# A change to a kernel

A Trainium2 kernel in Tile for eight cores. Each change is traced through the code before it is run; then its result is given, and at the end why.

## The inputs

From the reference program:

~~~python
D_MODEL = 1024
BATCH = 1
SEQ = 1024
DEPTH = 2
GRID_W = 64
CTX_LEN = 256
BLOCK = 128
RNN_WIDTH = D_MODEL
RNN_HEADS = RNN_WIDTH // 128
RNN_HEAD_DIM = RNN_WIDTH // RNN_HEADS
CONV_W = 4
CONV_LEFT = CONV_W // 2
LRU_C = 8.0
CMLP_WIDTH = D_MODEL // 2
CMLP_GROUPS = 4
CHUNK = 128
HEAD_DIM = 64
C_Q_HEADS = D_MODEL // (2 * HEAD_DIM)
C_KV_HEADS = C_Q_HEADS // 4
D_Q_HEADS = D_MODEL // (2 * HEAD_DIM)
D_KV_HEADS = D_Q_HEADS // 4
WINDOW = 128
ROPE_THETA = 10000.0
NEG_INF = -1e30
FFN_HIDDEN = -(-8 * D_MODEL // (3 * 256)) * 256
EVEN_SPLITS = (RNN_WIDTH, RNN_WIDTH, CMLP_WIDTH, CMLP_WIDTH)
EVEN_IN = sum(EVEN_SPLITS)
EVEN_MIX = RNN_WIDTH + CMLP_WIDTH
Q_SPLITS = (C_Q_HEADS * HEAD_DIM, D_Q_HEADS * HEAD_DIM)
KV_SPLITS = (C_KV_HEADS * HEAD_DIM, C_KV_HEADS * HEAD_DIM, D_KV_HEADS * HEAD_DIM, D_KV_HEADS * HEAD_DIM)
Q_COLS = sum(Q_SPLITS)
ODD_SPLITS = Q_SPLITS + KV_SPLITS
ODD_IN = sum(ODD_SPLITS)
ODD_MIX = Q_COLS
~~~

The reference program's inputs, by name, type and shape, before any split over the cores:

~~~text
x: bfloat16 [1, 1024, 1024]
c: bfloat16 [1, 1024]
ctx: bfloat16 [1, 256, 1024]
c_ctx: bfloat16 [1024]
ada_w: bfloat16 [2, 1024, 6144]
ada_b: bfloat16 [2, 6144]
ln1_g: bfloat16 [2, 1024]
ln1_b: bfloat16 [2, 1024]
ln2_g: bfloat16 [2, 1024]
ln2_b: bfloat16 [2, 1024]
ffn_w_in: bfloat16 [2, 1024, 5632]
ffn_w_out: bfloat16 [2, 2816, 1024]
ev_w_in: bfloat16 [1, 1024, 3072]
ev_w_out: bfloat16 [1, 1536, 1024]
rg_conv_w: bfloat16 [1, 4, 1024]
rg_conv_b: bfloat16 [1, 1024]
rg_gate_w: bfloat16 [1, 2, 2, 8, 128, 128]
rg_gate_b: bfloat16 [1, 2, 2, 1024]
rg_lambda: bfloat16 [1, 2, 1024]
cm_w_s: bfloat16 [1, 4, 128, 128]
cm_b_s: bfloat16 [1, 4, 128]
od_w_in: bfloat16 [1, 1024, 1536]
od_w_out: bfloat16 [1, 1024, 1024]
qn_g: bfloat16 [1, 64]
kn_g: bfloat16 [1, 64]
sink: bfloat16 [1, 8]
~~~

## The kernel

This version passes the check below. Parts that the changes do not touch are left out, as marked.

~~~python
import numpy as np
import ml_dtypes
import concourse.bass as bass
import concourse.tile as tile
from concourse import mybir
from concourse.libnrt import PhysicalAddress, get_dma_mask_from_physical, logical_to_physical_core_id
F32 = mybir.dt.float32
BF = mybir.dt.bfloat16
ACT = mybir.ActivationFunctionType
ALU = mybir.AluOpType
AX = mybir.AxisListType
GROUPS = [list(range(8))]
# ... lines 13 to 16 left out
NF = 22
# ... lines 18 to 25 left out
def _rope_tables():
    nf = 16
    row = np.repeat(np.arange(16, dtype=np.float32), 64)
# ... lines 29 to 33 left out
    st = np.stack([-s, s], axis=2).reshape(1024, 64)
    return np.concatenate([ct, st], axis=1).astype(np.float32)
def kernel(tc, ins, outs):
    nc = tc.nc
    PE, DVE, AC, PO, SP = nc.tensor, nc.vector, nc.scalar, nc.gpsimd, nc.sync
# ... lines 39 to 57 left out
    with stack:
        P = stack.enter_context(tc.sbuf_pool(name="persist", bufs=1))
        W = stack.enter_context(tc.sbuf_pool(name="wts", bufs=8))
        LN = stack.enter_context(tc.sbuf_pool(name="lnr", bufs=4))
        XP = stack.enter_context(tc.sbuf_pool(name="xp", bufs=2))
        Z1 = stack.enter_context(tc.sbuf_pool(name="z1", bufs=1))
        Z = stack.enter_context(tc.sbuf_pool(name="zpool", bufs=1))
        psA = stack.enter_context(tc.psum_pool(name="psA", bufs=4))
        psY = stack.enter_context(tc.psum_pool(name="psY", bufs=2))
        psT = stack.enter_context(tc.psum_pool(name="psT", bufs=2))
        def pa(name="pa"):
            return psA.tile([128, 512], F32, name=name, tag="pa")
        def pt(dt=BF, name="pt"):
            return psT.tile([128, 1024 if dt == BF else 512], dt, name=name, tag="pt")
# ... lines 72 to 78 left out
        SP.dma_start(out=crow[0:8, :], in_=ins["c"][0, :].rearrange("(k p) -> k p", p=128))
        SP.dma_start(out=crow[8:16, :], in_=ins["c_ctx"][:].rearrange("(k p) -> k p", p=128))
        ident = P.tile([128, 128], BF, name="ident")
        AC.dma_start(out=ident[:], in_=ident_d[:, :])
        ada1 = w8([128, 8, 256], "ada1")
        SP.dma_start(out=ada1[:], in_=ada_w[0, :, bass.ds(pid * 256, 256)].rearrange("(k p) c -> p k c", p=128))
# ... lines 85 to 87 left out
        PO.dma_start(out=adab[:, 0:256], in_=ada_b[0:1, bass.ds(pid * 256, 256)])
        prow = P.tile([11, 128], BF, name="prow")
        AC.dma_start(out=prow[9:11, :], in_=ins["rg_lambda"][0])
        SP.dma_start(out=prow[0:4, :], in_=ins["rg_conv_w"][0])
        SP.dma_start(out=prow[4:5, :], in_=ins["rg_conv_b"][:, :])
        PO.dma_start(out=prow[5:9, :], in_=ins["rg_gate_b"][0].rearrange("a b c -> (a b) c"))
        identf = P.tile([16, 16], F32, name="identf")
        PO.dma_start(out=identf[:], in_=identf_d[:, :])
        ones_r = P.tile([1, 128], BF, name="ones_r")
        DVE.memset(ones_r[:], 1.0)
        epst = P.tile([128, 1], F32, name="epst")
        DVE.memset(epst[:], EPS)
        xt_c = w8([128, 2, 1024], "xt_c")
        SP.dma_start(out=xt_c[:], in_=ctx[0].rearrange("(t p) d -> p t d", p=128))
# ... lines 102 to 113 left out
        MAN.enter_context(tc.manual_schedule(engines={mybir.EngineType.PE, mybir.EngineType.Activation, mybir.EngineType.DVE}))
# ... lines 115 to 127 left out
        with tc.collective(replica_groups=GROUPS, shared_outs=[ag1[:]], sems=1) as cc:
            inc = cc.remote_dma_broadcast_einops(ag1[:], arow1[:], remote_sem=cc.sems[0], repeat="R p c -> S (R p) c")
            cc.wait_inc(cc.sems[0], inc, acquire=[ag1[:]])
# ... lines 131 to 136 left out
        after(SP.dma_start(out=gw[:], in_=ins["rg_gate_w"][0, :, :, 0].rearrange("a b i j -> i (a b) j")), ag1_send)
        load_head(1, 0)
        lnrow = P.tile([64, 128], BF, name="lnrow")
        for n, nm in enumerate(("ln1_g", "ln1_b", "ln2_g", "ln2_b")):
# ... lines 141 to 150 left out
        after(SP.dma_start(out=wug[:], in_=evw[0, :, bass.ds(grp * 128 + 2048, 128)].rearrange("(k p) c -> p k c", p=128)), ag1_send)
        ada2 = w8([128, 8, 512], "ada2")
        after(SP.dma_start(out=ada2[:], in_=ada_w[0, :, bass.ds(pid * 512 + 2048, 512)].rearrange("(k p) c -> p k c", p=128)), ag1_send)
# ... lines 154 to 158 left out
        after(PO.dma_start(out=adab[:, 256:768], in_=ada_b[0:1, bass.ds(pid * 512 + 2048, 512)]), ag1_send)
        after(PO.dma_start(out=adab[:, 768:1536], in_=ada_b[1:2, bass.ds(pid * 768, 768)]), ag1_send)
        wsr = P.tile([128, 5, 128], BF, name="wsr")
        after(SP.dma_start(out=wsr[:, 0:4, :], in_=ins["cm_w_s"][0].rearrange("g p q -> p g q")), ag1_send)
        after(SP.dma_start(out=wsr[:, 4:5, :], in_=ins["cm_w_s"][0, bass.ds(grp, 1)].rearrange("g p q -> p g q")), ag1_send)
        bsr = P.tile([1, 5, 128], BF, name="bsr")
        after(SP.dma_start(out=bsr[0:1, 0:4, :], in_=ins["cm_b_s"][0:1]), ag1_send)
        after(SP.dma_start(out=bsr[0:1, 4:5, :], in_=ins["cm_b_s"][0:1, bass.ds(grp, 1)]), ag1_send)
# ... lines 167 to 201 left out
        for t in range(10):
            src = xt_c[:, t, :] if t < 2 else xt_l[(t - 2) // 4][:, (t - 2) % 4, :]
# ... lines 204 to 206 left out
            dst = xT[:, :, t * 128:(t + 1) * 128]
# ... lines 208 to 245 left out
        def ln_rows_c(nm, l):
            t = P.tile([128, 2, 128], BF, name=f"{nm}c_{l}")
            for h in range(2):
                src = ins[nm][l].rearrange("(h q c) -> h q c", h=2, q=4)[h].unsqueeze(1).to_broadcast([4, 32, 128])
# ... lines 250 to 252 left out
        after(PO.dma_start(out=xo[:], in_=x[0, bass.ds(pid * 128, 128), :]), wxs_last)
        co = P.tile([128, 2, 128], BF, name="co")
# ... lines 255 to 257 left out
        after(PO.dma_start(out=smat_t[:], in_=smat_d[:, :]), wxs_last)
        lgc, lbc = ln_rows_c("ln1_g", 0), ln_rows_c("ln1_b", 0)
        lnr = {}
        for nm in ("ln1_g", "ln1_b"):
# ... lines 262 to 267 left out
        for c0, c1 in ((0, 2), (258, 261), (1285, 1286)):
# ... lines 269 to 292 left out
        def ada_row(off, n, wt, now=True):
# ... lines 294 to 343 left out
        with tc.collective(replica_groups=GROUPS, shared_outs=[ag2b[:]], sems=1, stream="s2") as cc:
            inc = cc.remote_dma_broadcast_einops(ag2b[:], arow2[:], remote_sem=cc.sems[0], repeat="R p c -> S (R p) c")
            cc.wait_inc(cc.sems[0], inc, acquire=[ag2b[:]])
# ... lines 347 to 363 left out
        for s, (o, n) in enumerate(SEG):
            AC.activation(gg[:, o:o + n], gps[s][:, 0:n], ACT.Gelu_apprx_tanh, bias=bx[:, 2 + VEC[s]:3 + VEC[s]])
# ... lines 366 to 369 left out
        def vstats(i, src):
            st = M0.tile([128, 6], F32, name=f"vst{i}")
            DVE.bn_stats(st[:], src[:])
            DVE.bn_aggr(mvv[:, i, :], st[:])
        hg = xc
        hs = []
        for d in range(2):
# ... lines 377 to 379 left out
            if d == 0:
                DVE.tensor_tensor_scan(h[:], aa[:], ti[:], 0.0, ALU.mult, ALU.add)
                vstats(1, vcg)
                vstats(0, vg)
                AC.activation(rsv[:], mvv[:, :, 1], ACT.Sqrt, bias=epst[:])
                AC.copy(wsT[:].rearrange("p a b -> p (a b)"), wsps[:, 64:704])
                PO.tensor_tensor(hg[:], h[:], gg[:], ALU.mult)
            else:
                DVE.tensor_tensor_scan(h[:, 0:256][:, ::-1], aa[:, 0:256][:, ::-1], ti[:, 0:256][:, ::-1], 0.0, ALU.mult, ALU.add)
                DVE.tensor_tensor_scan(h[:, 256:1280][:, ::-1], aa[:, 256:1280][:, ::-1], ti[:, 256:1280][:, ::-1], h[:, 0:1], ALU.mult, ALU.add)
            hs.append(h)
        a2i = M0.tile([128, 8, 192], BF, name="a2i")
        DVE.reciprocal(rsv[:], rsv[:])
        vcn = M0.tile([128, 128], BF, name="vcn")
        DVE.tensor_scalar(vcn[:], vcg[:, bass.ds(grp * 128, 128)], mvv[:, 1, 0:1], rsv[:, 1:2], ALU.subtract, ALU.mult)
        mcp = pa("mcp")
# ... lines 396 to 399 left out
        for o, n, c0 in ((256, 1024, 0), (0, 256, 128)):
            DVE.tensor_tensor(a2i[:, :, c0:c0 + n // 8], rec[:, o:o + n].rearrange("p (s c) -> p s c", s=8),
                              hg[:, o:o + n].rearrange("p (s c) -> p s c", s=8), ALU.add)
# ... lines 403 to 406 left out
        with tc.collective(replica_groups=GROUPS, shared_outs=[a2o[:]], sems=1) as cc:
            inc = cc.remote_dma_broadcast_einops(a2o[:], a2i[:], remote_sem=cc.sems[0], rearrange="R p S f -> S p R f")
            cc.wait_inc(cc.sems[0], inc, acquire=[a2o[:]])
            a2a_send = cc.last_trigger
        for nm in ("ln2_g", "ln2_b"):
            lnr[nm], ld = ln_rows(nm, 0, PO)
            after(ld, a2a_send)
        kg = P.tile([128, 64], BF, name="kg")
        after(PO.dma_start(out=kg[:], in_=ins["kn_g"][0:1, :].to_broadcast([128, 64])), a2a_send)
        qg = P.tile([128, 64], BF, name="qg")
        after(PO.dma_start(out=qg[:], in_=ins["qn_g"][0:1, :].to_broadcast([128, 64])), a2a_send)
        rope = P.tile([128, 2, 64], F32, name="rope")
        after(PO.dma_start(out=rope[:], in_=rope_d[bass.ds(pid * 128, 128), :].rearrange("p (a b) -> p a b", a=2)), a2a_send)
        mask = P.tile([128, 3, 128], BF, name="mask")
        after(PO.dma_start(out=mask[:], in_=mask_d[bass.ds(pid, 1)].rearrange("a p t k -> (a p) t k")), a2a_send)
        snk = P.tile([128, 8], BF, name="snk")
        after(PO.dma_start(out=snk[:], in_=ins["sink"][0:1, :].to_broadcast([128, 8])), a2a_send)
# ... lines 424 to 427 left out
        mps = pt(BF)
        for j in range(10):
            PE.transpose(mps[:, j * 16:(j + 1) * 16], ag2b[:, j * 128:(j + 1) * 128], ident[0:16, 0:16])
# ... lines 431 to 435 left out
        def make_ab(key, sh, sc, g, b):
            A = P.tile([128, 8], F32, name=f"A{key}")
            DVE.scalar_tensor_tensor(A[:], sc, 1.0, g, ALU.add, ALU.mult)
            B = P.tile([128, 8], F32, name=f"B{key}")
            DVE.scalar_tensor_tensor(B[:], sc, 1.0, b, ALU.add, ALU.mult)
            DVE.tensor_tensor(B[:], B[:], sh, ALU.add)
            AB[key] = (A, B)
        for v, nm in ((0, "l"), (1, "c")):
            make_ab(f"f0{nm}", m2[:, v, 8:16], m2[:, v, 16:24], lnT[:, 0, 0, :], lnT[:, 1, 0, :])
            make_ab(f"m1{nm}", m3[:, v, 0:8], m3[:, v, 8:16], lnT[:, 2, 0, :], lnT[:, 3, 0, :])
        make_ab("f1l", m3[:, 0, 24:32], m3[:, 0, 32:40], lnT[:, 0, 1, :], lnT[:, 1, 1, :])
        def bcast_cols(name, l, m, ctxv):
            pieces = []
            c0 = m * 1024
            while c0 < (m + 1) * 1024:
                if l == 0:
                    r, o = (c0 - 2048) // 512, (c0 - 2048) % 512
                    n, off = 512 - o, o
                else:
                    r, o = c0 // 768, c0 % 768
                    n, off = 768 - o, 512 + o
                n = min(n, (m + 1) * 1024 - c0, 512 - (c0 - m * 1024) % 512)
                pieces.append((c0 - m * 1024, r, off, n))
                c0 += n
            if not ctxv:
                t = P.tile([128, 1024], BF, name=name)
                for hf in range(2):
                    ps = pa()
                    for (d0, r, off, n) in pieces:
                        if d0 // 512 != hf:
                            continue
                        PE.matmul(ps[:, d0 - hf * 512:d0 - hf * 512 + n], ident[0:16, 2 * r:2 * r + 1].to_broadcast([16, 128]), ag2b[:, off:off + n], start=True, stop=True)
                    (DVE.tensor_copy if name == "g1l0" and hf else AC.copy)(t[:, hf * 512:(hf + 1) * 512], ps[:])
                return t
            t = P.tile([128, 2, 128], BF, name=name)
            ps = pa()
            for (d0, r, off, n) in pieces:
                for s in range(n // 128):
                    c = d0 + s * 128
                    hf, q = c // 512, (c // 128) % 4
                    PE.matmul(ps[32 * q:32 * q + 32, hf * 128:hf * 128 + 128], ident[0:16, 2 * r + 1:2 * r + 2].to_broadcast([16, 32]), ag2b[:, off + s * 128:off + s * 128 + 128], start=True, stop=True,
                              tile_position=(0, 32 * q))
            AC.copy(t[:].rearrange("p a b -> p (a b)"), ps[:, 0:256])
            return t
        g1l0 = bcast_cols("g1l0", 0, 2, False)
        g1c0 = bcast_cols("g1c0", 0, 2, True)
        g2l0 = bcast_cols("g2l0", 0, 5, False)
        mxp = pa("mxp")
        PE.matmul(mxp[:], ones_r[:], bsr[0:1, 0:4, :], start=True, stop=False, skip_group_check=True)
        for g in range(4):
            PE.matmul(mxp[:, g * 128:(g + 1) * 128], vn[:, g * 128:(g + 1) * 128], wsT[:, g, :], start=False, stop=(g == 3), skip_group_check=True)
        gmT = M0.tile([128, 4, 128], BF, name="gmT")
        DVE.tensor_tensor(gmT[:].rearrange("p a b -> p (a b)"), mxp[:], uT[:], ALU.mult)
        MAN.close()
        def z_half(z, st, hf, yps, g, hres, first):
            sl = slice(hf * 512, (hf + 1) * 512)
            t = Z.tile([128, 512], F32, name="zt", tag="zt")
            DVE.tensor_tensor(t[:], yps[:], g[:, sl], ALU.mult)
            if first:
                DVE.scalar_tensor_tensor(z[:, sl], hres[:, sl], ALPHA, t[:], ALU.mult, ALU.add)
# ... lines 496 to 501 stand in the diff
            rs = Z.tile([128, 1], F32, name="rs", tag="rs")
            AC.activation(rs[:], mv[:, 1:2], ACT.Sqrt, bias=epst[:])
            DVE.reciprocal(rs[:], rs[:])
            for hf in range(2):
                sl = slice(hf * 512, (hf + 1) * 512)
                DVE.tensor_scalar(zn[:, sl], z[:, sl], mv[:, 0:1], rs[:], ALU.subtract, ALU.mult)
        def lat_transposed(zn, key, dstT):
            A, B = AB[key]
            ps2 = (pt(), pt())
            for k in range(8):
                PE.transpose(ps2[k // 4][:, (k % 4) * 128:(k % 4 + 1) * 128], zn[:, k * 128:(k + 1) * 128], ident[:])
            for j in range(4):
                for e in range(2):
                    k = 4 * e + j
                    src = ps2[e][:, j * 128:(j + 1) * 128]
                    if e == 0:
                        DVE.tensor_scalar(dstT[:, k, 0:128], src, A[:, k:k + 1], B[:, k:k + 1], ALU.mult, ALU.add)
                    else:
                        AC.activation(dstT[:, k, 0:128], src, ACT.Identity, bias=B[:, k:k + 1], scale=A[:, k:k + 1])
        def residual(zn, gname, bname, l, hres):
            g, b = lnr[gname], lnr[bname]
            PO.tensor_tensor(hres[:], zn[:], g[:], ALU.mult)
            PO.tensor_tensor(hres[:], hres[:], b[:], ALU.add)
            PO.tensor_scalar(hres[:], hres[:], ALPHA, 0.0, ALU.mult, ALU.add)
            if l == 0:
                for nm in (gname, bname):
                    lnr[nm], _ = ln_rows(nm, 1, PO)
        def ctx_ln(yps, g, hres, first, key, dstT, off):
            z = Z.tile([128, 256], F32, name="zc", tag="zc")
            DVE.tensor_tensor(z[:], yps[:, 0:256], g[:].rearrange("p a b -> p (a b)"), ALU.mult)
            hr = hres[:].rearrange("p a b -> p (a b)")
            if first:
                DVE.scalar_tensor_tensor(z[:], hr, ALPHA, z[:], ALU.mult, ALU.add)
            else:
                DVE.tensor_tensor(z[:], hr, z[:], ALU.add)
            st = Z.tile([128, 6], F32, name="cst", tag="cst")
            DVE.bn_stats(st[:], z[:])
# ... lines 539 to 544 stand in the diff
            DVE.tensor_copy(ms[:], sp[:, 0:2])
            vr = Z.tile([128, 1], F32, name="cvr", tag="cvr")
            DVE.tensor_tensor(vr[:], ms[:, 0:1], ms[:, 0:1], ALU.mult)
            DVE.tensor_tensor(vr[:], ms[:, 1:2], vr[:], ALU.subtract)
            AC.activation(vr[:], vr[:], ACT.Sqrt, bias=epst[:])
# ... lines 550 to 563 stand in the diff
            return evo[k // 4][:, k % 4, :]
        x2T = XP.tile([128, 8, 160], BF, name="x2T", tag="x")
        yc = psY.tile([128, 512], F32, name="yc", tag="y")
        yl = [psY.tile([128, 512], F32, name="yl", tag="y")]
        def lat_out(y, hf, ks):
            for k in ks:
                lhs = a2o[:, k, 0:128] if k < 8 else gmT[:, k - 8, :]
                PE.matmul(y[:], lhs, evo_k(k)[:, hf * 512:(hf + 1) * 512], start=(k == 0), stop=(k == 11))
        for k in range(12):
            lhs = a2o[:, k, 128:160] if k < 8 else gcs[:, k - 8, :]
            if k == 8:
                lat_out(yl[0], 0, range(8))
            for hf in range(2):
                for q in range(4):
                    c0 = hf * 512 + q * 128
                    PE.matmul(yc[32 * q:32 * q + 32, hf * 128:(hf + 1) * 128], lhs, evo_k(k)[:, c0:c0 + 128],
                              start=(k == 0 and hf == 0), stop=(k == 11), tile_position=(0, 32 * q), skip_group_check=True)
        zl = Z1.tile([128, 1024], F32, name="zl", tag="z")
        stl = P.tile([128, 2, 6], F32, name="stl")
        for hf in range(2):
            if hf == 0:
                y = yl[0]
                lat_out(y, 0, range(8, 12))
            else:
# ... lines 588 to 594 stand in the diff
        g2l1 = bcast_cols("g2l1", 1, 5, False)
        zn1 = Z1.tile([128, 1024], BF, name="zn1", tag="zn")
        ln_finish(zl, stl, zn1)
        lat_transposed(zn1, "f0l", x2T)
        hres = P.tile([128, 1024], F32, name="hres")
        residual(zn1, "ln1_g", "ln1_b", 0, hres)
        hc = P.tile([128, 2, 128], F32, name="hc")
        hcf = hc[:].rearrange("p a b -> p (a b)")
        PO.tensor_tensor(hcf, znc[:], lgc[:].rearrange("p a b -> p (a b)"), ALU.mult)
        PO.tensor_tensor(hcf, hcf, lbc[:].rearrange("p a b -> p (a b)"), ALU.add)
        PO.tensor_scalar(hcf, hcf, ALPHA, 0.0, ALU.mult, ALU.add)
        MBP.__exit__(None, None, None)
        M0P.__exit__(None, None, None)
        HP = stack.enter_context(tc.sbuf_pool(name="hid", bufs=1))
        SGP = stack.enter_context(tc.sbuf_pool(name="sgp", bufs=3))
        fin, fout = ins["ffn_w_in"], ins["ffn_w_out"]
        def load_ffn(l, sends):
            wi, wo = [], []
            for i in range(11):
                t = w8([128, 8, 512], f"wi{l}")
                for u in range(2):
                    ld = SP.dma_start(out=t[:, :, u * 256:(u + 1) * 256],
                                      in_=fin[l, :, u * 2816 + i * 256:u * 2816 + (i + 1) * 256].rearrange("(k p) c -> p k c", p=128))
                    if 2 * i + u >= sends[0]:
                        after(ld, sends[1])
                    elif sends[2] is not None:
                        after(ld, sends[2])
                wi.append(t)
            for hf in range(2):
                for f0, nf in ((0, 8), (8, 8), (16, 6)):
                    t = w8([128, nf, 512], f"wo{l}")
                    SP.dma_start(out=t[:], in_=fout[l, f0 * 128:(f0 + nf) * 128, hf * 512:(hf + 1) * 512].rearrange("(f p) c -> p f c", p=128))
                    wo.append(t)
            return wi, wo
        def ffn_in(wi, xx, n, hid):
            for i in range(11):
                gp, up = pa("gp"), pa("up")
                for ps, u in ((gp, 0), (up, 1)):
                    for fi in range(2):
                        for k in range(8):
                            c0 = u * 256 + fi * 128
                            PE.matmul(ps[:, fi * n:(fi + 1) * n], wi[i][:, k, c0:c0 + 128], xx[:, k, 0:n], start=(k == 0), stop=(k == 7))
                sg = SGP.tile([128, 320], BF, name="sg", tag="sg")
                AC.activation(sg[:, 0:2 * n], gp[:, 0:2 * n], ACT.Silu)
                DVE.tensor_tensor(hid[:, 2 * i:2 * i + 2, :].rearrange("p a b -> p (a b)"), sg[:, 0:2 * n], up[:, 0:2 * n], ALU.mult)
        def wo_f(wo, hf, f):
            return wo[hf * 3 + f // 8][:, f % 8, :]
        wi0, wo0 = load_ffn(0, (2, a2a_send, ag2_send))
        odi = []
        for i in (2, 0, 1):
            t = w8([128, 8, 512], "odi")
            SP.dma_start(out=t[:], in_=odw[0, :, i * 512:(i + 1) * 512].rearrange("(k p) c -> p k c", p=128))
            odi.append(t)
        wkv, wcq, wdq = odi
        odo = []
        for i in range(2):
            t = w8([128, 4, 1024], "odo")
            SP.dma_start(out=t[:], in_=ins["od_w_out"][0, i * 512:(i + 1) * 512, :].rearrange("(k p) c -> p k c", p=128))
# ... lines 653 to 675 stand in the diff
        KW = AT.tile([128, 2, 3, 128], BF, name="KW")
        QT = AT.tile([128, 2, 8, 128], BF, name="QT")
        PO.memset(KT[64:128], 0.0)
        PO.memset(KT[64:65], 1.0)
        PO.memset(klr[64:128], 0.0)
        PO.memset(klr[64:65], 1.0)
        PO.memset(KW[64:128], 0.0)
        PO.memset(KW[64:65], 1.0)
        PO.memset(QT[64:128], 0.0)
        snkf = AT.tile([128, 8], F32, name="snkf")
        PO.tensor_copy(snkf[:], snk[:])
        def swap16(ap):
            return ap.rearrange("p (a b c) -> p a b c", a=2, b=2)[:, :, ::-1, :]
        tabs = {}
        for nm, g in (("q", qg), ("k", kg)):
            ca = AT.tile([128, 64], F32, name="ca" + nm)
            PO.tensor_tensor(ca[:], rope[:, 0, :], g[:], ALU.mult)
            sa = AT.tile([128, 64], F32, name="sa" + nm)
            gs = AT.tile([128, 64], F32, name="gs" + nm)
            PO.tensor_copy(gs[:].rearrange("p (a b c) -> p a b c", a=2, b=2), swap16(g[:]))
# ... lines 696 to 786 stand in the diff
        VL = AT.tile([128, 8, 4, 65], BF, name="VL")
        with tc.collective(replica_groups=GROUPS, shared_outs=[klr[0:64], VL[:]], sems=2) as cc:
            inc = cc.remote_dma_broadcast_einops(klr[0:64], kls[:], remote_sem=cc.sems[0], repeat="R p a c -> S p R a c")
            cc.wait_inc(cc.sems[0], inc, acquire=[klr[0:64]])
# ... lines 791 to 811 stand in the diff
        O = AT.tile([128, 2, 8, 64], BF, name="O")
        AC.activation(mx[0:1, 0, 0, 0:1], QT[0:1, 0, 7, 127:128], ACT.Exp)
        esk = AT.tile([128, 8], F32, name="esk")
        PT = stack.enter_context(tc.sbuf_pool(name="ptp", bufs=6))
        def max_steps(b, kv):
            steps = []
            for h in range(4 * kv, 4 * kv + 4):
                if b == 1:
                    def win(h=h):
                        ps = pa("smw")
                        PE.matmul(ps[:, 0:384], QT[:, 1, h, :], KW[:, kv, :, :], start=True, stop=False)
                        PE.matmul(ps[:, 0:384], ident[:], mask[:], start=False, stop=True)
                        DVE.reduce_max(mx[:, 1, h, 0:1], ps[:, 0:384], AX.X)
                    def cx(h=h):
                        ps = pa("smc")
                        PE.matmul(ps[:, 0:256], QT[:, 1, h, :], KT[:, 2 + kv, 0:256], start=True, stop=True)
                        DVE.reduce_max(mx[:, 1, h, 1:2], ps[:, 0:256], AX.X)
                    steps += [win, cx]
                else:
                    for t in range(3):
                        def gl(h=h, t=t):
                            ps = pa("smg")
                            n = 256 if t == 0 else 512
                            keys = KT[:, kv, :] if t == 0 else klr[:, 4 * t - 4:4 * t, kv, :]
                            PE.matmul(ps[:, 0:n], QT[:, 0, h, :], keys, start=True, stop=True)
                            DVE.reduce_max(mx[:, 0, h, t:t + 1], ps[:, 0:n], AX.X)
                        steps.append(gl)
            def fin():
                hsl = slice(4 * kv, 4 * kv + 4)
                DVE.reduce_max(nm_[:, b, hsl], mx[:, b, hsl], AX.X, negate=True)
                if b == 1:
                    DVE.tensor_tensor(esk[:, hsl], snkf[:, hsl], nm_[:, 1, hsl], ALU.add)
                    AC.activation(esk[:, hsl], esk[:, hsl], ACT.Exp)
                rp = pt(F32, "rp")
                for h in range(4):
                    PE.matmul(rp[64:65, h * 128:(h + 1) * 128], nm_[:, b, 4 * kv + h:4 * kv + h + 1], ident[:], start=True, stop=True, tile_position=(0, 64))
                AC.copy(QT[64:65, b, hsl, :].rearrange("p a b -> p (a b)"), rp[64:65, :])
            return steps, fin
        def soft_steps(b, kv):
            oacc = psY.tile([128, 512], F32, name="oacc", tag="y")
            qrhs = QT[:, b, 4 * kv:4 * kv + 4, :].rearrange("p a b -> p (a b)")
            tiles = [(KT[:, 2 * b + kv, t * 128:(t + 1) * 128], VC[:, t, 2 * b + kv, :], None) for t in range(2)]
            if b == 0:
                tiles += [(klr[:, r, kv, :], VL[:, r, kv, :], None) for r in range(8)]
            else:
                tiles += [(KW[:, kv, t, :], VW[:, t, kv, :], {0: 0, 2: 2}.get(t)) for t in range(3)]
            pTs = {}
            def score(i):
                kt, vt, mi = tiles[i]
                sp = pt(F32, "sT")
                PE.matmul(sp[:], kt, qrhs, start=True, stop=(mi is None))
                if mi is not None:
                    PE.matmul(sp[:].rearrange("p (h q) -> p h q", h=4), mask[:, mi, :], ident[:].unsqueeze(1).to_broadcast([128, 4, 128]), start=False, stop=True)
                pTs[i] = PT.tile([128, 512], BF, name="pT", tag="pT")
                AC.activation(pTs[i][:], sp[:], ACT.Exp)
            def av(i):
                for h in range(4):
                    PE.matmul(oacc[:, h * 65:(h + 1) * 65], pTs[i][:, h * 128:(h + 1) * 128], tiles[i][1], start=(i == 0 and h == 0), stop=(i == len(tiles) - 1), skip_group_check=True)
            def fin():
                ov = oacc[:, 0:260].rearrange("p (h d) -> p h d", h=4)
                den = AT.tile([128, 4], F32, name=f"den{b}{kv}")
                if b == 1:
                    DVE.tensor_tensor(den[:], ov[:, :, 64], esk[:, 4 * kv:4 * kv + 4], ALU.add)
                    DVE.reciprocal(den[:], den[:])
                else:
                    DVE.reciprocal(den[:], ov[:, :, 64])
                DVE.tensor_tensor(O[:, b, 4 * kv:4 * kv + 4, :], ov[:, :, 0:64], den[:].unsqueeze(2).to_broadcast([128, 4, 64]), ALU.mult)
# ... lines 879 to 898 left out
        def run_max(t=None, upto=0):
            nonlocal done, t_max
            while done < len(mseq) and (done < upto or (t is not None and t_max <= t)):
# ... lines 902 to 905 left out
        for gi, g in enumerate(order):
            run_max(upto=first[gi])
            t_soft = max(t_soft, ready[first[gi]] + 1.2)
            for st in soft_steps(*g):
                run_max(t=t_soft)
                st()
                t_soft += 0.5
        OT = AT.tile([128, 8, 128], BF, name="OT")
        ops = pt()
        of = O[:].rearrange("p b h d -> p (b h d)")
        for k in range(8):
            PE.transpose(ops[:, k * 128:(k + 1) * 128], of[:, k * 128:(k + 1) * 128], ident[:])
        DVE.tensor_copy(OT[:, 0:4, :].rearrange("p a b -> p (a b)"), ops[:, 0:512])
        AC.copy(OT[:, 4:8, :].rearrange("p a b -> p (a b)"), ops[:, 512:1024])
        x4T = XP.tile([128, 8, 128], BF, name="x4T", tag="x")
        zl3 = Z1.tile([128, 1024], F32, name="zl3", tag="z")
        stl3 = P.tile([128, 2, 6], F32, name="stl3")
        for hf in range(2):
            y = psY.tile([128, 512], F32, name="yl", tag="y")
            for k in range(8):
                PE.matmul(y[:], OT[:, k, :], odo[k // 4][:, k % 4, hf * 512:(hf + 1) * 512], start=(k == 0), stop=(k == 7))
            z_half(zl3, stl3, hf, y, g1l1, hres, False)
        zn3 = Z1.tile([128, 1024], BF, name="zn3", tag="zn")
        ln_finish(zl3, stl3, zn3)
        lat_transposed(zn3, "f1l", x4T)
        residual(zn3, "ln1_g", "ln1_b", 1, hres)
        lg, lb = lnr["ln2_g"], lnr["ln2_b"]
        hid1 = HP.tile([128, NF, 128], BF, name="hid1", tag="hid")
        ffn_in(wi1, x4T, 128, hid1)
        zl4 = Z1.tile([128, 1024], F32, name="zl4", tag="z")
        stl4 = P.tile([128, 2, 6], F32, name="stl4")
        for hf in range(2):
            y = lat_half(wo1, hid1, hf)
            z_half(zl4, stl4, hf, y, g2l1, hres, False)
        evs = [w8([128, 8, 512], "ev") for _ in range(2)]
        mv4 = Z.tile([128, 2], F32, name="mv4", tag="mv")
        DVE.bn_aggr(mv4[:], stl4[:].rearrange("p a b -> p (a b)"))
        rs4 = Z.tile([128, 1], F32, name="rs4", tag="rs")
        AC.activation(rs4[:], mv4[:, 1:2], ACT.Sqrt, bias=epst[:])
        DVE.reciprocal(rs4[:], rs4[:])
        obs = []
        for hf in range(2):
            sl = slice(hf * 512, (hf + 1) * 512)
# ... lines 949 to 953 left out
        with tc.collective(replica_groups=GROUPS, shared_outs=[e[:] for e in evs], sems=2) as cc:
            for arm in tc.SwitchCoreId([mybir.EngineType.Pool, mybir.EngineType.SP]):
                me = arm.logical % 8
                dst = PhysicalAddress.from_phys(logical_to_physical_core_id(arm.logical - me, arm.node_id_4, trn_type="TRN2"), node_id=arm.node_id_4)
                mask = get_dma_mask_from_physical(int(arm) % 128, logical_to_physical_core_id(arm.logical - me, arm.node_id_4, trn_type="TRN2"))
                for hf in range(2):
                    cc.remote_dma(evs[hf][:, me, :], obs[hf][:], remote_sem=cc.sems[hf], pid=dst.pnc, routing_id=dst.rid, dma_engine_mask=mask)
                if me == 0:
                    peers = [get_dma_mask_from_physical(logical_to_physical_core_id(arm.logical + r, arm.node_id_4, trn_type="TRN2"), int(arm) % 128) for r in range(8)]
                    for hf in range(2):
                        cc.wait_inc(cc.sems[hf], sum(bin(m).count("1") for m in peers), acquire=[evs[hf][:]])
                    for hf in range(2):
                        SP.dma_start(out=out[0, :, hf * 512:(hf + 1) * 512].rearrange("(r p) c -> p r c", p=128), in_=evs[hf][:])
~~~

## The check

Each version is built for the chip and then run in the instruction-level simulator with its race detector on. The run must end, and the outputs must be finite and agree with the reference within bounds. A version can fail by a data race, a semaphore race, a deadlock, NaN or inf, wrong values, a read of memory that it has not written, or a refusal by the build. The simulator fills memory that was never written with NaN and refuses most reads of bytes that still belong to an earlier tile. Tile gives a tile its slot at its first write; tiles of one tag take their slots in the order in which the code first writes them, while other ready work may be reordered; a deadlock over slots is found when the kernel is built.

## Change 1, to the kernel above

~~~diff
--- before.py
+++ after.py
@@ -496,6 +496,22 @@
             else:
                 DVE.tensor_tensor(z[:, sl], hres[:, sl], t[:], ALU.add)
             DVE.bn_stats(st[:, hf, :], z[:, sl])
+        def z_part(z, st, j, c0, yps, g, hres):
+            n = yps.shape[1]
+            sl = slice(c0, c0 + n)
+            t = Z.tile([128, 512], F32, name="zt", tag="zt")
+            DVE.tensor_tensor(t[:, 0:n], yps, g[:, sl], ALU.mult)
+            DVE.tensor_tensor(z[:, sl], hres[:, sl], t[:, 0:n], ALU.add)
+            for u in range(n // 256):
+                DVE.bn_stats(st[:, j + u, :], z[:, c0 + u * 256:c0 + (u + 1) * 256])
+        def lat_out_ln(wo, hid, z, st, g, hres):
+            y = lat_half(wo, hid, 0)
+            z_part(z, st, 0, 0, y[:], g, hres)
+            for u in range(2):
+                y = psY.tile([128, 512], F32, name="yl", tag="y")
+                for f in range(NF):
+                    PE.matmul(y[:, 0:256], hid[:, f, 0:128], wo_f(wo, 1, f)[:, u * 256:(u + 1) * 256], start=(f == 0), stop=(f == NF - 1))
+                z_part(z, st, 2 + u, 512 + 256 * u, y[:, 0:256], g, hres)
         def ln_finish(z, st, zn):
             mv = Z.tile([128, 2], F32, name="mv", tag="mv")
             DVE.bn_aggr(mv[:], st[:].rearrange("p a b -> p (a b)"))
@@ -539,6 +555,7 @@
             mv = Z.tile([128, 2], F32, name="cmv", tag="cmv")
             DVE.bn_aggr(mv[:], st[:])
             DVE.scalar_tensor_tensor(mv[:, 1:2], mv[:, 0:1], mv[:, 0:1], mv[:, 1:2], ALU.mult, ALU.add)
+            yield
             sp = pt(F32, "sp")
             PE.matmul(sp[:, 0:2], smat_t[:], mv[:], start=True, stop=True)
             ms = Z.tile([128, 2], F32, name="cms", tag="cms")
@@ -550,14 +567,16 @@
             DVE.reciprocal(vr[:], vr[:])
             zn = Z.tile([128, 256], BF, name="znc", tag="znc")
             DVE.tensor_scalar(zn[:], z[:], ms[:, 0:1], vr[:], ALU.subtract, ALU.mult)
+            yield
             A, B = AB[key]
             ps = pt()
             for hf in range(2):
                 PE.transpose(ps[:, hf * 128:(hf + 1) * 128], zn[:, hf * 128:(hf + 1) * 128], ident[:])
+            yield
             tmp = Z.tile([128, 8, 32], F32, name="ctmp", tag="ctmp")
             DVE.tensor_tensor(tmp[:], ps[:, 0:256].rearrange("p (k c) -> p k c", k=8), A[:].unsqueeze(2).to_broadcast([128, 8, 32]), ALU.mult)
             DVE.tensor_tensor(dstT[:, :, off:off + 32], tmp[:], B[:].unsqueeze(2).to_broadcast([128, 8, 32]), ALU.add)
-            return zn
+            yield zn
         gcs = M0.tile([128, 4, 32], BF, name="gcs")
         DVE.tensor_copy(gcs[:], a2o[:, bass.ds(chk * 4, 4), 160:192])
         def evo_k(k):
@@ -588,7 +607,7 @@
                 y = psY.tile([128, 512], F32, name="yl", tag="y")
                 lat_out(y, 1, range(12))
             if hf == 0:
-                znc = ctx_ln(yc, g1c0, co, True, "f0c", x2T, 128)
+                znc = list(ctx_ln(yc, g1c0, co, True, "f0c", x2T, 128))[-1]
             z_half(zl, stl, hf, y, g1l0, xo, True)
         g2c0 = bcast_cols("g2c0", 0, 5, True)
         g1l1 = bcast_cols("g1l1", 1, 2, False)
@@ -653,23 +672,11 @@
             odo.append(t)
         hid0 = HP.tile([128, NF, 160], BF, name="hid0", tag="hid")
         ffn_in(wi0, x2T, 160, hid0)
-        x3T = XP.tile([128, 8, 160], BF, name="x3T", tag="x")
-        zl2 = Z1.tile([128, 1024], F32, name="zl2", tag="z")
-        stl2 = P.tile([128, 2, 6], F32, name="stl2")
         def lat_half(wo, hid, hf):
             y = psY.tile([128, 512], F32, name="yl", tag="y")
             for f in range(NF):
                 PE.matmul(y[:], hid[:, f, 0:128], wo_f(wo, hf, f), start=(f == 0), stop=(f == NF - 1))
             return y
-        y = lat_half(wo0, hid0, 0)
-        z_half(zl2, stl2, 0, y, g2l0, hres, False)
-        yc = pa("yc2")
-        for f in range(NF):
-            for hf in range(2):
-                for q in range(4):
-                    PE.matmul(yc[32 * q:32 * q + 32, hf * 128:(hf + 1) * 128], hid0[:, f, 128:160], wo_f(wo0, hf, f)[:, q * 128:(q + 1) * 128],
-                              start=(f == 0 and hf == 0), stop=(f == NF - 1), tile_position=(0, 32 * q), skip_group_check=True)
-        ctx_ln(yc, g2c0, hc, False, "m1c", x3T, 128)
         AT = stack.enter_context(tc.sbuf_pool(name="attn", bufs=1))
         KT = AT.tile([128, 4, 256], BF, name="KT")
         klr = AT.tile([128, 8, 4, 128], BF, name="klr")
@@ -696,91 +703,61 @@
             PO.tensor_tensor(sa[:], rope[:, 1, :], gs[:], ALU.mult)
             tabs[nm] = (ca[:], sa[:])
         tabs["n"] = (rope[:, 0, :], rope[:, 1, :])
-        kvc = pa("kvc")
-        for k in range(8):
-            for q in range(4):
-                PE.matmul(kvc[32 * q:32 * q + 32, 0:128], x3T[:, k, 128:160], wkv[:, k, q * 128:(q + 1) * 128],
-                          start=(k == 0), stop=(k == 7), tile_position=(0, 32 * q))
-        kvcs = AT.tile([128, 128], BF, name="kvcs")
-        AC.copy(kvcs[:], kvc[:, 0:128])
-        sqc = AT.tile([32, 128], F32, name="sqc")
-        AC.activation(sqc[:], kvc[0:32, 0:128], ACT.Square)
-        ssc = AT.tile([32, 2], F32, name="ssc")
-        DVE.tensor_reduce(ssc[:], sqc[:].rearrange("p (h d) -> p h d", h=2), AX.X, ALU.add)
-        AC.activation(ssc[:], ssc[:], ACT.Sqrt, bias=epst[0:32, :], scale=1.0 / 64)
-        DVE.reciprocal(ssc[:], ssc[:])
-        for h in range(2):
-            DVE.scalar_tensor_tensor(kvcs[0:32, h * 64:(h + 1) * 64], kvc[0:32, h * 64:(h + 1) * 64], ssc[:, h:h + 1], kg[0:32, :], ALU.mult, ALU.mult)
-        kcs = AT.tile([64, 4, 32], BF, name="kcs")
-        for b, p0 in enumerate((0, 64)):
-            kcp = pt()
-            for j in range(2):
-                PE.transpose(kcp[0:64, j * 32:(j + 1) * 32], kvcs[p0:p0 + 32, j * 64:(j + 1) * 64], ident[p0:p0 + 32, p0:p0 + 32])
-            DVE.tensor_copy(kcs[:, 2 * b:2 * b + 2, :].rearrange("p a b -> p (a b)"), kcp[0:64, 0:64])
-        vcd = nc.dram_tensor("vcd", [32, 256], BF)
-        PO.dma_start(out=vcd[:, 0:128], in_=kvcs[32:64, :])
-        PO.dma_start(out=vcd[:, 128:256], in_=kvcs[96:128, :])
-        vcg_d = nc.dram_tensor("vcg_d", [256, 256], BF)
-        kcr = AT.tile([64, 8, 4, 32], BF, name="kcr")
-        with tc.collective(replica_groups=GROUPS, shared_outs=[kcr[:], vcg_d[:, :]], sems=2) as cc:
-            inc = cc.remote_dma_broadcast_einops(kcr[:], kcs[:], remote_sem=cc.sems[0], repeat="R p a c -> S p R a c")
-            cc.wait_inc(cc.sems[0], inc, acquire=[kcr[:]])
-            inc = cc.remote_dma_broadcast_einops(vcg_d[:, :], vcd[:, :], remote_sem=cc.sems[1], repeat="R t c -> S (R t) c")
-            cc.wait_inc(cc.sems[1], inc, acquire=[vcg_d[:, :]])
-        y = lat_half(wo0, hid0, 1)
-        z_half(zl2, stl2, 1, y, g2l0, hres, False)
+        kca = AT.tile([128, 2, 2, 64], F32, name="kca")
+        ksa = AT.tile([128, 2, 4, 2, 16], F32, name="ksa")
+        for b, nm in enumerate(("k", "n")):
+            for h in range(2):
+                PO.tensor_copy(kca[:, b, h, :], tabs[nm][0])
+                PO.tensor_copy(ksa[:, b, 2 * h:2 * h + 2], tabs[nm][1].rearrange("p (a e c) -> p a e c", a=2, e=2))
+        MAN2 = contextlib.ExitStack()
+        MAN2.enter_context(tc.manual_schedule(engines={mybir.EngineType.PE, mybir.EngineType.Activation, mybir.EngineType.DVE}))
+        x3T = XP.tile([128, 8, 128], BF, name="x3T", tag="x")
+        x3c = AT.tile([128, 8, 32], BF, name="x3c")
+        zl2 = Z1.tile([128, 1024], F32, name="zl2", tag="z")
+        stl2 = P.tile([128, 4, 6], F32, name="stl2")
+        lat_out_ln(wo0, hid0, zl2, stl2, g2l0, hres)
+        yc = pa("yc2")
+        for f in range(NF):
+            for hf in range(2):
+                for q in range(4):
+                    PE.matmul(yc[32 * q:32 * q + 32, hf * 128:(hf + 1) * 128], hid0[:, f, 128:160], wo_f(wo0, hf, f)[:, q * 128:(q + 1) * 128],
+                              start=(f == 0 and hf == 0), stop=(f == NF - 1), tile_position=(0, 32 * q), skip_group_check=True)
         zn2 = Z1.tile([128, 1024], BF, name="zn2", tag="zn")
         ln_finish(zl2, stl2, zn2)
         lat_transposed(zn2, "m1l", x3T)
-        residual(zn2, "ln2_g", "ln2_b", 0, hres)
-        for j in range(4):
-            PO.tensor_copy(KT[0:64, j, 0:256].rearrange("p (r c) -> p r c", r=8), kcr[:, :, j, :])
-        VC = AT.tile([128, 2, 4, 65], BF, name="VC")
-        PO.memset(VC[:, :, :, 64:65], 1.0)
-        for t in range(2):
-            SP.dma_start(out=VC[:, t, :, 0:64], in_=vcg_d[t * 128:(t + 1) * 128, :].rearrange("p (j d) -> p j d", j=4))
-        def proj(wt, nm):
-            ps = pa(nm)
-            for k in range(8):
+        def proj(ps, wt, ks):
+            for k in ks:
                 PE.matmul(ps[:], x3T[:, k, 0:128], wt[:, k, :], start=(k == 0), stop=(k == 7))
-            return ps
-        def rms(ps, c0, nh, nm):
-            sq = AT.tile([128, nh * 64], F32, name="sq" + nm)
-            AC.activation(sq[:], ps[:, c0:c0 + nh * 64], ACT.Square)
-            ss = AT.tile([128, nh], F32, name="ss" + nm)
-            DVE.tensor_reduce(ss[:], sq[:].rearrange("p (h d) -> p h d", h=nh), AX.X, ALU.add)
-            AC.activation(ss[:], ss[:], ACT.Sqrt, bias=epst[:], scale=1.0 / 64)
-            DVE.reciprocal(ss[:], ss[:])
-            return ss
-        def rope_apply(dst, ps, c0, nh, tab, rs, nm):
-            ca, sa = tabs[tab]
-            xn = AT.tile([128, nh, 64], F32, name="xn" + nm)
-            src = ps[:, c0:c0 + nh * 64].rearrange("p (h d) -> p h d", h=nh)
-            if rs is not None:
-                DVE.tensor_tensor(xn[:], src, rs[:].unsqueeze(2).to_broadcast([128, nh, 64]), ALU.mult)
-            else:
-                AC.copy(xn[:], src)
-            t1 = AT.tile([128, nh, 64], F32, name="t1" + nm)
-            DVE.tensor_tensor(t1[:], xn[:], ca.unsqueeze(1).to_broadcast([128, nh, 64]), ALU.mult)
-            t2 = AT.tile([128, nh, 64], F32, name="t2" + nm)
-            v4 = lambda ap: ap.rearrange("p h (a b c) -> p (h a) b c", a=2, b=2)
-            for b in range(2):
-                xs = xn[:].rearrange("p h (a b c) -> p h a b c", a=2, b=2)[:, :, :, 1 - b, :]
-                so = t2[:].rearrange("p h (a b c) -> p h a b c", a=2, b=2)[:, :, :, b, :]
-                sv = sa.rearrange("p (a b c) -> p a b c", a=2, b=2)[:, :, b, :].unsqueeze(1).to_broadcast([128, nh, 2, 16])
-                PO.tensor_tensor(so, xs, sv, ALU.mult)
-            DVE.tensor_tensor(dst, t1[:], t2[:], ALU.add)
-        kvp = proj(wkv, "kvp")
-        krs = rms(kvp, 0, 2, "k")
-        kn_ = AT.tile([128, 4, 64], BF, name="kn_")
-        rope_apply(kn_[:, 0:2, :], kvp, 0, 2, "k", krs, "ck")
-        rope_apply(kn_[:, 2:4, :], kvp, 256, 2, "n", None, "dk")
+        c1 = ctx_ln(yc, g2c0, hc, False, "m1c", x3c, 0)
+        next(c1)
+        kvp, dqp = pa("kvp"), pa("dqp")
+        proj(kvp, wkv, range(6))
+        next(c1)
+        proj(kvp, wkv, range(6, 8))
+        next(c1)
+        proj(dqp, wdq, range(6))
+        kss = AT.tile([128, 2], F32, name="kss")
+        ksq = AT.tile([128, 2, 64], F32, name="ksq")
+        for h in range(2):
+            AC.activation(ksq[:, h, :], kvp[:, h * 64:(h + 1) * 64], ACT.Square, accum_out=kss[:, h:h + 1])
+        AC.activation(kss[:], kss[:], ACT.Sqrt, bias=epst[:], scale=1.0 / 64)
         vl = AT.tile([128, 4, 65], BF, name="vl")
-        DVE.memset(vl[:, :, 64:65], 1.0)
+        PO.memset(vl[:, :, 64:65], 1.0)
         for b in range(2):
             AC.copy(vl[:, 2 * b:2 * b + 2, 0:64], kvp[:, 128 + 256 * b:256 + 256 * b].rearrange("p (h d) -> p h d", h=2))
+        kt1 = AT.tile([128, 2, 128], F32, name="kt1")
+        kt2 = AT.tile([128, 2, 128], F32, name="kt2")
+        DVE.tensor_tensor(kt1[:], kvp[:].rearrange("p (b y) -> p b y", b=2)[:, :, 0:128], kca[:].rearrange("p b h d -> p b (h d)"), ALU.mult)
+        for e in range(2):
+            DVE.tensor_tensor(kt2[:].rearrange("p b (x e c) -> p b x e c", x=4, e=2)[:, :, :, e, :],
+                              kvp[:].rearrange("p (b x e c) -> p b x e c", b=2, x=8, e=2)[:, :, 0:4, 1 - e, :], ksa[:, :, :, e, :], ALU.mult)
+        kn_ = AT.tile([128, 4, 64], BF, name="kn_")
+        DVE.tensor_tensor(kt1[:, 0, :], kt1[:, 0, :], kt2[:, 0, :], ALU.add)
+        DVE.tensor_tensor(kn_[:, 2:4, :].rearrange("p h d -> p (h d)"), kt1[:, 1, :], kt2[:, 1, :], ALU.add)
+        DVE.reciprocal(kss[:], kss[:])
+        DVE.tensor_tensor(kn_[:, 0:2, :], kt1[:, 0, :].rearrange("p (h d) -> p h d", h=2), kss[:].unsqueeze(2).to_broadcast([128, 2, 64]), ALU.mult)
         kps = pt()
-        for j in range(4):
+        for j in (2, 3, 0, 1):
             PE.transpose(kps[0:64, j * 128:(j + 1) * 128], kn_[:, j, :], ident[:])
         kls = AT.tile([64, 4, 128], BF, name="kls")
         DVE.tensor_copy(kls[:].rearrange("p a b -> p (a b)"), kps[0:64, 0:512])
@@ -791,21 +768,101 @@
             inc = cc.remote_dma_broadcast_einops(VL[:], vl[:], remote_sem=cc.sems[1], repeat="R p a c -> S p R a c")
             cc.wait_inc(cc.sems[1], inc, acquire=[VL[:]])
             vl_send = cc.last_trigger
-        wi1, wo1 = load_ffn(1, (0, vl_send, None))
-        for b, (wt, tab, nm) in enumerate(((wcq, "q", "cq"), (wdq, "n", "dq"))):
-            qp = proj(wt, "qp" + nm)
-            rs = rms(qp, 0, 8, nm) if b == 0 else None
-            qn = AT.tile([128, 8, 64], BF, name="qn" + nm)
-            rope_apply(qn[:], qp, 0, 8, tab, rs, nm)
-            qps = pt()
-            for h in range(8):
-                PE.transpose(qps[0:64, h * 128:(h + 1) * 128], qn[:, h, :], ident[:])
-            AC.mul(QT[0:64, b].rearrange("p a b -> p (a b)"), qps[0:64, :], 0.125)
+        proj(dqp, wdq, range(6, 8))
+        next(c1)
+        kvc = pa("kvc")
+        for k in range(8):
+            for q in range(4):
+                PE.matmul(kvc[32 * q:32 * q + 32, 0:128], x3c[:, k, :], wkv[:, k, q * 128:(q + 1) * 128],
+                          start=(k == 0), stop=(k == 7), tile_position=(0, 32 * q))
+        kvcs = AT.tile([128, 128], BF, name="kvcs")
+        AC.copy(kvcs[:], kvc[:, 0:128])
+        ssc = AT.tile([32, 2], F32, name="ssc")
+        sqc = AT.tile([32, 2, 64], F32, name="sqc")
+        for h in range(2):
+            AC.activation(sqc[:, h, :], kvc[0:32, h * 64:(h + 1) * 64], ACT.Square, accum_out=ssc[:, h:h + 1])
+        AC.activation(ssc[:], ssc[:], ACT.Sqrt, bias=epst[0:32, :], scale=1.0 / 64)
+        vcd = nc.dram_tensor("vcd", [32, 256], BF)
+        PO.dma_start(out=vcd[:, 0:128], in_=kvcs[32:64, :])
+        PO.dma_start(out=vcd[:, 128:256], in_=kvcs[96:128, :])
+        cqp = pa("cqp")
+        proj(cqp, wcq, range(4))
+        def q_rope_dve(qp, tab):
+            ca, sa = tabs[tab]
+            t1 = AT.tile([128, 8, 64], F32, name="t1" + tab)
+            DVE.tensor_tensor(t1[:], qp[:].rearrange("p (h d) -> p h d", h=8), ca.unsqueeze(1).to_broadcast([128, 8, 64]), ALU.mult)
+            return t1
+        dt1 = q_rope_dve(dqp, "n")
+        dt2 = AT.tile([128, 8, 64], F32, name="t2n")
+        for e in range(2):
+            DVE.tensor_tensor(dt2[:].rearrange("p h (a e c) -> p h a e c", a=2, e=2)[:, :, :, e, :],
+                              dqp[:].rearrange("p (h a e c) -> p h a e c", h=8, a=2, e=2)[:, :, :, 1 - e, :],
+                              tabs["n"][1].rearrange("p (a e c) -> p a e c", a=2, e=2)[:, :, e, :].unsqueeze(1).to_broadcast([128, 8, 2, 16]), ALU.mult)
+        DVE.reciprocal(ssc[:], ssc[:])
+        kcn = AT.tile([32, 128], BF, name="kcn")
+        for h in range(2):
+            DVE.scalar_tensor_tensor(kcn[:, h * 64:(h + 1) * 64], kvc[0:32, h * 64:(h + 1) * 64], ssc[:, h:h + 1], kg[0:32, :], ALU.mult, ALU.mult)
+        dqn = AT.tile([128, 8, 64], BF, name="dqn")
+        DVE.tensor_tensor(dqn[:], dt1[:], dt2[:], ALU.add)
+        kcs = AT.tile([64, 4, 32], BF, name="kcs")
+        kcp = pt()
+        for b, p0 in enumerate((0, 64)):
+            for j in range(2):
+                PE.transpose(kcp[0:64, (2 * b + j) * 32:(2 * b + j + 1) * 32], (kcn[:] if b == 0 else kvcs[64:96, :])[:, j * 64:(j + 1) * 64], ident[p0:p0 + 32, p0:p0 + 32])
+        DVE.tensor_copy(kcs[:].rearrange("p a b -> p (a b)"), kcp[0:64, 0:128])
+        vcg_d = nc.dram_tensor("vcg_d", [256, 256], BF)
+        kcr = AT.tile([64, 8, 4, 32], BF, name="kcr")
+        with tc.collective(replica_groups=GROUPS, shared_outs=[kcr[:], vcg_d[:, :]], sems=2) as cc:
+            inc = cc.remote_dma_broadcast_einops(vcg_d[:, :], vcd[:, :], remote_sem=cc.sems[1], repeat="R t c -> S (R t) c")
+            cc.wait_inc(cc.sems[1], inc, acquire=[vcg_d[:, :]])
+            inc = cc.remote_dma_broadcast_einops(kcr[:], kcs[:], remote_sem=cc.sems[0], repeat="R p a c -> S p R a c")
+            cc.wait_inc(cc.sems[0], inc, acquire=[kcr[:]])
+            kc_send = cc.last_trigger
+        proj(cqp, wcq, range(4, 8))
+        cxn = AT.tile([128, 8, 64], F32, name="cxn")
+        csq = AT.tile([128, 8, 64], F32, name="csq")
+        AC.copy(cxn[:], cqp[:].rearrange("p (h d) -> p h d", h=8))
+        ct1 = q_rope_dve(cqp, "q")
+        AC.activation(csq[:].rearrange("p h d -> p (h d)"), cqp[:], ACT.Square)
+        ct2 = AT.tile([128, 8, 64], F32, name="t2q")
+        for e in range(2):
+            PO.tensor_tensor(ct2[:].rearrange("p h (a e c) -> p h a e c", a=2, e=2)[:, :, :, e, :],
+                             cxn[:].rearrange("p h (a e c) -> p h a e c", a=2, e=2)[:, :, :, 1 - e, :],
+                             tabs["q"][1].rearrange("p (a e c) -> p a e c", a=2, e=2)[:, :, e, :].unsqueeze(1).to_broadcast([128, 8, 2, 16]), ALU.mult)
+        def q_transposed(qn, b):
+            for hf in range(2):
+                qps = pt()
+                for h in range(4):
+                    PE.transpose(qps[0:64, h * 128:(h + 1) * 128], qn[:, 4 * hf + h, :], ident[:])
+                dst = QT[0:64, b, 4 * hf:4 * hf + 4, :].rearrange("p a b -> p (a b)")
+                if hf == 0:
+                    AC.mul(dst, qps[0:64, 0:512], 0.125)
+                else:
+                    DVE.tensor_scalar(dst, qps[0:64, 0:512], 0.125, None, ALU.mult)
+        q_transposed(dqn, 1)
+        css = AT.tile([128, 8], F32, name="css")
+        DVE.tensor_reduce(css[:], csq[:], AX.X, ALU.add)
+        AC.activation(css[:], css[:], ACT.Sqrt, bias=epst[:], scale=1.0 / 64)
+        VC = AT.tile([128, 2, 4, 65], BF, name="VC")
+        PO.memset(VC[:, :, :, 64:65], 1.0)
+        for j in range(4):
+            PO.tensor_copy(KT[0:64, j, 0:256].rearrange("p (r c) -> p r c", r=8), kcr[:, :, j, :])
+        for t in range(2):
+            SP.dma_start(out=VC[:, t, :, 0:64], in_=vcg_d[t * 128:(t + 1) * 128, :].rearrange("p (j d) -> p j d", j=4))
         VW = AT.tile([128, 3, 2, 65], BF, name="VW")
         slots = ((pid * 7) // 8, pid, 7 - ((7 - pid) * 7) // 8)
+        DVE.reciprocal(css[:], css[:])
+        DVE.tensor_tensor(ct1[:], ct1[:], ct2[:], ALU.add)
+        cqn = AT.tile([128, 8, 64], BF, name="cqn")
+        DVE.tensor_tensor(cqn[:], ct1[:], css[:].unsqueeze(2).to_broadcast([128, 8, 64]), ALU.mult)
         for t, sl in enumerate(slots):
             DVE.tensor_copy(KW[0:64, :, t, :], klr[0:64, bass.ds(sl, 1), 2:4, :].rearrange("p o j c -> p (o j) c"))
-            DVE.tensor_copy(VW[:, t, :, :], VL[:, bass.ds(sl, 1), 2:4, :].rearrange("p o j c -> p (o j) c"))
+        q_transposed(cqn, 0)
+        MAN2.close()
+        for t, sl in enumerate(slots):
+            PO.tensor_copy(VW[:, t, :, :], VL[:, bass.ds(sl, 1), 2:4, :].rearrange("p o j c -> p (o j) c"))
+        residual(zn2, "ln2_g", "ln2_b", 0, hres)
+        wi1, wo1 = load_ffn(1, (0, kc_send, None))
         mx = AT.tile([128, 2, 8, 3], F32, name="mx")
         nm_ = AT.tile([128, 2, 8], BF, name="nm_")
         DVE.tensor_copy(mx[:, 1, :, 2], snkf[:])
~~~

### Trace

1. The diff in order.
- `z_part`, `lat_out_ln` added: tags `zt`, `y`; tile `stl2`; indices `j + u`, `c0`.
- `ctx_ln` becomes a generator with four yields; tags `zc`, `znc`, `ctmp`, two `pt` tiles.
- First caller becomes `list(ctx_ln(...))[-1]`.
- FFN 0 output moves below the Pool setup; `x3T` shrinks to 128 columns; `x3c`, `kca`, `ksa` are new.
- `MAN2` puts PE, Activation and DVE in manual order.
- K projection and rope rewritten on DVE; `accum_out` sums; `kps` order 2, 3, 0, 1.
- The `klr`/`VL` collective now precedes the `kcr`/`vcg_d` collective.
- Context K: `kcn`, and one `kcp` tile for four transposes.
- Q path rewritten; `q_transposed` in halves; `VW` copies, `residual` and `load_ffn(1)` moved down.

2. Is `stl2` fully written and evenly weighted? The first `z_part` has n=512, j=0: `bn_stats` rows 0 and 1 over z columns 0:256 and 256:512. Then u=0 writes row 2 from 512:768, and u=1 writes row 3 from 768:1024. All four rows count 256 elements, so `bn_aggr` over `[128, 4, 6]` sees equal pieces. `lat_half` and `wo_f` are defined before the call to `lat_out_ln`. Closed by `stl2 = P.tile([128, 4, 6], ...)`.

3. Does the generator run far enough? The yields fall after the variance fix, after `zn`, after the transposes, and at `yield zn`. The first caller drains all four and takes the last item, so `znc` is `zn`. The second has four `next(c1)`: before the K projection, after its k 0..5, after its k 6..7, and after `proj(dqp, wdq, range(6, 8))`. The fourth writes `x3c[:, :, 0:32]`, and the `kvc` matmuls follow. Every k of `x3c` is written before it is read.

4. Can manual order deadlock over slots?
- `y` has two slots: the third tile needs the first, whose reader `z_part` stands earlier.
- `pa` has four: `yc2` is last read in the first `next(c1)`. Then `kvp`, `dqp`, `kvc`, `cqp` are at most four, and the readers of `kvp` precede `kvc`.
- `pt` has two: `lat_transposed` takes both and reads both. `sp` is then read within its own `next`. The context transpose tile is open while `kps` is written, which makes two; `kps` is read into `kls`, and the fourth `next` reads the other. `kcp` follows with a slot free.
- W has eight buffers if `w8` draws on it, though its lines are left out. Six `wo0` tiles plus `wkv` and `wcq` make eight; `wdq` waits for a `wo0` release, and the last `wo0` reader, `yc`, stands before `proj(dqp, ...)`.
No wait points to a later instruction.

5. The rope shapes. `kvp` as `(b x e c)` is 2·8·2·16 = 512 columns. `[:, :, 0:4, 1 - e, :]` gives [128,2,4,16], with b stepping 256, x 32 and c 1: three free dims, matching the three 3-D patterns that the Trainium skill gives for this DVE form. `ksa[:, :, :, e, :]` has the same shape, and both of its b slices and both h pairs are written by Pool. `kt1` takes columns 0:128 and 256:384, the K columns. RMS scaling moves after the rotation, which is linear per head, so the value stays. Pool touches only SBUF here: `cxn` is an Activation copy of `cqp`. Each DVE product takes at most one PSUM input.

6. Do ACT and DVE collide on `kvp` or `cqp`, for instance `AC.copy(cxn...)` beside `ct1`? Two different engines on one bank of one tensor are serialized by Tile's bank tracking. That closes this case, but the same tracking gives two TensorE instructions queue order only, so PE pairs need their own look.

7. PE pairs in one bank, old pattern first. The removed code had `for b, p0 in enumerate((0, 64)):` with `kcp = pt()` inside the loop: a tile per b, hence a bank per b. The new code has `kcp = pt()` above that loop, so all four transposes write one tile:
- b=0, j=0: input `kcn[:, 0:64]`, partitions 0–31, identity `ident[0:32, 0:32]`, output `kcp[0:64, 0:32]`.
- b=0, j=1: same partitions, output columns 32:64.
- b=1, j=0: input `kvcs[64:96, 0:64]`, identity `ident[64:96, 64:96]`, output `kcp[0:64, 64:96]`.
- b=1, j=1: same rows, output columns 96:128.
A bf16 `pt` tile is 1024 × 2 = 2048 bytes, exactly one bank. All four outputs lie in partitions 0–63 of that bank.

8. Is there an order between b=0, j=1 and b=1, j=0? Their contraction rows start at partitions 0 and 64 with K=32, so they are row tiles 0 and 64. The Trainium skill's TensorE page says that tiles in different row groups run concurrently, with starts about 4 ns apart; its PSUM page says that different row tiles may not access one bank at the same time, that software must synchronize them, and that `PSUM_COLLISION` was measured for two such writes into one bank and quadrant. The disjoint column ranges do not help, since the rule goes by bank and quadrant.

9. Could something still separate them? The four transposes are adjacent in the manual PE order. The b=1 input `kvcs` is written by `AC.copy(kvcs[:], kvc[:, 0:128])`, well before; `kcn` is written later by DVE, so it gates b=0. Once b=0 can start, b=1 has every input ready, with no DVE or ACT reader of `kcp` in between; the only reader is `DVE.tensor_copy(kcs[:]..., kcp[0:64, 0:128])` after all four. Tile adds no semaphore between them: both writers are TensorE. The in-order completion stated for matmuls does not remove the simultaneous access to the bank. The suspicion stands.

10. Does another new place do the same? `kps` and `qps` transposes read 128 input partitions, one row tile. `kvc` and `yc2` use K=128 with column tiles (0, 32q), which write separate quadrants of a bank; different column tiles are allowed there. Only `kcp` mixes rows 0 and 64.

11. The collectives. `kls` and `vl` are complete before the first; `kcs` and `vcd` before the second. Each `wait_inc` keeps its own send's `cc.sems` index, 1 for `vcg_d` and 0 for `kcr`, so the swap of the two sends leaves the pairing intact. `kc_send` is taken after both sends, and `load_ffn(1)` comes later. `VC` loads and `KT` copies stand after the waits. The late `residual(zn2, ...)` writes `hres` after the `z_part` reads, and attention does not use it.

12. Remaining operands. `vl`: Pool writes column 64, ACT writes 0:64, so all 65 exist before the broadcast. `kss` and `ssc` are written per head through `accum_out` before the Sqrt. In bytes per partition, the `attn` pool drops about 20.5 KB (`xn`, `t1`, `t2`, `sq`, `qn` sets) and gains about 20.3 KB, so space does not grow. Whether `contextlib` is bound by name sits in left-out lines.

13. Forecast. Slots, generator, shapes and collectives close. The one fault found is the shared `kcp` bank: row tiles 0 and 64 write partitions 0–63 of it back to back with nothing between them. It arises on any schedule, since the PE order is fixed, and should surface as a PSUM bank conflict between two TensorE writes when the run reaches the context K transposes.

Verdict before the run: it fails with a data race (chance of passing: 13 in 100).

### Result

The version failed with a data race.

~~~text
concourse.bass_interp.WorkerRaceCondition: Worker process crashed during simulation: 1 (exit code 1), 2 (exit code 1), 3 (exit code 1), 4 (exit code 1), 5 (exit code 1), 6 (exit code 1), 7 (exit code 1), 8 (exit code 1)
Worker 1 raised bass_rust.PsumBankConflict: PSUM bank conflict (core 0): PE WRITE(pt_1977) and the earlier PE WRITE(pt_1977) both use PSUM bank 7, partitions 0-31, and nothing orders them: the earlier instruction is PE instruction #2210 and engine PE is only synchronized with PE instructions through #2198. PSUM collision: two Tensor Engine matmuls from different row tiles (stationary operands at SBUF partitions 0 and 64, tiling mode 32x64) write the same PSUM bank quadrant (partitions 0-63 and 0-63) without ordering. The PE array runs different row tiles of one tiling mode concurrently; on trn [cut]
Prior Instruction I-1979 :  PE Matmult out=[dt.bfloat16@pt_1977_set+32:[[1024, 64], [1, 32]]] in=[dt.bfloat16@ident_131_set:[[128, 32], [1, 32]], dt.bfloat16@kcn_1971_set+64:[[128, 32], [1, 64]]] start_tensor_calc=True stop_tensor_calc=True is_transpose=True tile_size=(32, 64) tile_position=(0, 0) ldweights=False  layer=timed_kernel
Current Instruction I-1980 :  PE Matmult out=[dt.bfloat16@pt_1977_set+64:[[1024, 64], [1, 32]]] in=[dt.bfloat16@ident_131_set+8256:[[128, 32], [1, 32]], dt.bfloat16@kvcs_1951_set+8192:[[128, 32], [1, 64]]] start_tensor_calc=True stop_tensor_calc=True is_transpose=True tile_size=(32, 64) tile_position=(64, 0) ldweights=False  layer=timed_kernel
Prior Instruction Traceback:
File "kernel.py", line 811, in kernel
PE.transpose(kcp[0:64, (2 * b + j) * 32:(2 * b + j + 1) * 32], (kcn[:] if b == 0 else kvcs[64:96, :])[:, j * 64:(j + 1) * 64], ident[p0:p0 + 32, p0:p0 + 32])
~~~

## Trying a fix

Steps 7 and 8 found this: I-1979 (earlier, PE #2210, ordered only through #2198) is b=0, j=1; I-1980 is b=1, j=0. Both write bank 7, tile pt_1977, from row tiles 0 and 64. The message is cut. Each b needs its own bank.

~~~diff
--- before.py
+++ after.py
@@ -806,9 +806,9 @@
         DVE.tensor_tensor(dqn[:], dt1[:], dt2[:], ALU.add)
         kcs = AT.tile([64, 4, 32], BF, name="kcs")
-        kcp = pt()
         for b, p0 in enumerate((0, 64)):
+            kcp = pt()
             for j in range(2):
-                PE.transpose(kcp[0:64, (2 * b + j) * 32:(2 * b + j + 1) * 32], (kcn[:] if b == 0 else kvcs[64:96, :])[:, j * 64:(j + 1) * 64], ident[p0:p0 + 32, p0:p0 + 32])
-        DVE.tensor_copy(kcs[:].rearrange("p a b -> p (a b)"), kcp[0:64, 0:128])
+                PE.transpose(kcp[0:64, j * 32:(j + 1) * 32], (kcn[:] if b == 0 else kvcs[64:96, :])[:, j * 64:(j + 1) * 64], ident[p0:p0 + 32, p0:p0 + 32])
+            DVE.tensor_copy(kcs[:, 2 * b:2 * b + 2, :].rearrange("p a b -> p (a b)"), kcp[0:64, 0:64])
         vcg_d = nc.dram_tensor("vcg_d", [256, 256], BF)
         kcr = AT.tile([64, 8, 4, 32], BF, name="kcr")
~~~

Each b now has its own `pt` tile and bank, so row tiles 0 and 64 never share one. The two slots suffice: `kps` and the context transpose tile are read earlier, and each `kcp` is read before `q_transposed` needs its slot. The two copies fill all four rows of `kcs`, and no SBUF space is added. The remaining risk is a fault later in the rewritten Q path or collectives that the abort hid. Chance of passing: 82 in 100.

The patched version passed the check.

The run confirms that one `kcp` tile per `b` removes the conflict, and no fault showed in the later Q path or the collectives; the patched version was not run on a chip. The patch cures the fault, since row tiles 0 and 64 now write separate banks. It gives up the shared `kcp` tile and single copy into `kcs`: there are two tiles and two copies again. No other printed place needs mending.

## Why change 1 failed

The deciding rule is in the Trainium skill's PSUM page: different row tiles may not access one bank at the same time, and software must synchronize them. Tile adds nothing beyond queue order between two TensorE writes to one bank of one tile. Before the change a `kcp` tile per `b` protected these lines, because two live tiles never share a bank.

A chip has this hazard too: `PSUM_COLLISION` with status 1004, or silently wrong sums, was measured for such matmul pairs. That the bf16 transposes here behave in the same way is inferred from those matmuls.

The trace in hindsight. Steps 7 to 9 decided it, and they hold: they name the tile, the pair of transposes and the missing reader between them.

Step 12's figures hold when `sqc`, remade at the same 512 bytes in another shape, is counted on both sides: without padding, 20520 bytes are dropped and 20264 gained. Without `sqc` they are 20008 and 19752. The pool shrinks by 256 bytes either way.

The simulation started, so the version was built: no slot deadlock was found in building, and `contextlib`, left open in step 12 because its line is left out, is bound. Step 4 guessed that `w8` draws on W; the build bears out its result. The patched version keeps the generator, rope and collective code of steps 2 to 6 and 11, and it passed.

To carry over. When transposes or matmuls whose operands start at different partitions are merged into one PSUM tile, check whether two row tiles of one tiling mode now write the same bank and quadrant; disjoint columns and PE queue order do not separate them. Separate banks do, and so does a wait that lets the first row tile's write finish before the other starts, so a bank for each `b` is one cure and not the only one.
